# A change to a kernel

A Trainium2 kernel in raw Bass. Each change is traced through the code before it is run; then its result is given, and at the end why.

## The inputs

From the reference program:

~~~python
D_MODEL = 2048
BATCH = 1
SEQ = 256
DEPTH = 1
POOL_WINDOWS = (2, 4, 8, 16)
POOL_GROUPS = 4
POOL_WIDTH = D_MODEL // 2
POOL_GROUP_DIM = POOL_WIDTH // POOL_GROUPS
GLA_HEADS = 4
GLA_KEY_DIM = D_MODEL // 2
GLA_VALUE_DIM = D_MODEL
GLA_HEAD_K = GLA_KEY_DIM // GLA_HEADS
GLA_HEAD_V = GLA_VALUE_DIM // GLA_HEADS
GLA_GATE_RANK = 16
GLA_GATE_TAU = 16.0
GLA_CHUNK = 64
D_FF = -(-8 * D_MODEL // (3 * 256)) * 256
N_BRANCHES = 2
EPS = 1e-6
IN_SIZES = (POOL_WIDTH, GLA_KEY_DIM, GLA_KEY_DIM, GLA_VALUE_DIM, GLA_GATE_RANK, GLA_VALUE_DIM, N_BRANCHES * D_MODEL)
D_IN = sum(IN_SIZES)
DEPTH_2 = 2
MEM_TOKENS = 256
ROPE_THETA = 10000.0
Q_BLOCK = 128
MLA_HEADS = D_MODEL // 256
QK_NOPE_DIM = 128
QK_ROPE_DIM = 64
QK_HEAD_DIM = QK_NOPE_DIM + QK_ROPE_DIM
V_HEAD_DIM = 128
Q_LORA_RANK = D_MODEL // 4
KV_LORA_RANK = D_MODEL // 8
MLA_WIDTH = MLA_HEADS * V_HEAD_DIM
CONV_WIDTH = D_MODEL // 4
CONV_K = 3
MEM_HEADS = 4
MEM_HEAD_DIM = D_MODEL // 16
def setup_inputs(seed=0):
    out = dict(first_inputs(seed))
    for name, value in second_inputs(seed + 1).items():
        if name != "x":
            out[name + "_2"] = value
    return out
def setup_inputs(seed=0):
    import zlib
    import numpy as np
    out = dict(_drawn_inputs(seed))
    spreads = {}
    factors = {'b_branch_gates': 8.0,
     'q_norm_g_2': 8.0,
     'kv_norm_g_2': 8.0,
     'mem_norm_g_2': 8.0,
     'post_norm_g_2': 3.627}
    for name, (base, spread) in spreads.items():
        noise = np.random.default_rng([zlib.crc32(name.encode()), seed]).standard_normal(out[name].shape)
        drawn = base * np.exp(spread * noise) if base else spread * noise
        out[name] = __import__('jax').numpy.asarray(drawn.astype(out[name].dtype))
    for name, factor in factors.items():
        out[name] = (out[name] * factor).astype(out[name].dtype)
    return out
~~~

## The kernel

This version passes the check below. Parts that the changes do not touch are left out, as marked.

~~~python
from contextlib import ExitStack
import numpy as np
import concourse.bass as bass
from concourse import mybir
F32 = mybir.dt.float32
F32R = mybir.dt.float32r
I32 = mybir.dt.int32
ACT = mybir.ActivationFunctionType
ALU = mybir.AluOpType
AX = mybir.AxisListType
T = 256
DM = 2048
# ... lines 13 to 15 left out
NRAW, NSPLIT, AHEAD = 6, 4, 3
# ... lines 17 to 27 left out
def shape_constants():
    c = np.zeros((128, C_END), np.float32)
    c[:, C_ID:C_ID + 128] = np.eye(128, dtype=np.float32)
    for l, m in enumerate(LEVELS):
        for i in range(128):
            ref = (i // (2 * m)) * 2 * m + m - 1
            lo, hi = (ref + 1, i) if i > ref else (i + 1, ref)
            for o in ((l,) if l < 4 else (l, l + 4)):
                c[lo:hi + 1, C_M + o * 128 + i] = 1.0 / 16.0
# ... lines 37 to 45 left out
    for g, w in enumerate((2, 4, 8, 16)):
        for t in range(256):
            lo = max(t + 1 - w, 0)
            pm[lo:t + 1, g, t] = 1.0 / (t + 1 - lo)
# ... lines 50 to 79 left out
    def dve(self, fn, *waits, stage="dve_bg"):
        return self.put("vector", stage, fn, waits)
    def act(self, fn, *waits, stage="act_bg"):
        return self.put("scalar", stage, fn, waits)
# ... lines 84 to 87 left out
class Halves:
    def __init__(self, h, l):
        self.h, self.l, self.ready, self.read = h, l, {}, None
class Group:
    def __init__(self, act, cols, kts, per, fin, gain=None):
        self.act, self.cols, self.kts, self.per, self.fin, self.gain = act, cols, kts, per, fin, gain
        self.n = sum(w for _, w in cols)
        self.renews = ()
def turns(n):
    for _ in range(n):
        yield
def build(nc, a, cst, cpool, gains, out):
    with ExitStack() as ctx:
# ... lines 101 to 114 left out
        RA, RB, RC = 68, 100, 132
        def halves(name, nk, off_h, off_l):
            return Halves(at(name + "h", [128, nk, T], off_h, F32R), at(name + "l", [128, nk, T], off_l, F32R))
        pm = [ctx.enter_context(nc.psum_tensor(f"pm{i}", [128, 2, 512], F32)) for i in range(2)]
        pb = {i: ctx.enter_context(nc.psum_tensor(f"pb{i}", [128, 512], F32)) for i in (4, 5, 6, 7)}
# ... lines 120 to 122 left out
        done = {}
# ... lines 124 to 139 left out
        def pump():
            for g in list(gens):
# ... lines 142 to 155 left out
        def split(ps_view, dst, kt0, n, gname, gi, toks):
            if gname is None:
                h = q.act(lambda e: e.activation(dst.h[:, kt0:kt0 + n, :], ps_view, ACT.Copy), *toks, stage="act_h")
                return q.dve(lambda e: e.tensor_tensor(dst.l[:, kt0:kt0 + n, :], ps_view,
                                                       dst.h[:, kt0:kt0 + n, :].bitcast(F32), ALU.subtract),
                             h, stage="dve_l")
            for j in range(n):
                h = q.act(lambda e, j=j: e.activation(dst.h[:, kt0 + j, :], ps_view[:, j, :], ACT.Copy,
                                                      scale=gcol(gname, gi + j)), *toks, t_gain, stage="act_h")
            for j in range(n):
                l = q.dve(lambda e, j=j: e.scalar_tensor_tensor(
                    dst.l[:, kt0 + j, :], ps_view[:, j, :], gcol(gname, gi + j),
                    dst.h[:, kt0 + j, :].bitcast(F32), ALU.mult, ALU.subtract), h, t_gain, stage="dve_l")
            return l
        def transposes(src, toks, nft, dst, kt0, gname=None, gi=0, free=(), after=None, lead=2):
            pending = None
            yield from turns(lead)
            def evacuate(p):
                b, i, n, t = p
                view = pb[b][:, 0:n * T].rearrange("p (n t) -> p n t", t=T)
                l = split(view, dst, kt0 + i, n, gname, gi + i, (t, *free))
# ... lines 177 to 179 left out
            for i in range(0, nft, 2):
# ... lines 181 to 196 left out
                if after is not None:
                    after(t)
                yield
            evacuate(pending)
        def copy_transposed(src, toks, nft, dst, put, free=(), after=None):
            yield from turns(2)
            for i in range(0, nft, 2):
# ... lines 204 to 215 left out
                c = q.act(lambda e, i=i, n=n, view=view: e.activation(dst(i, n), view, ACT.Copy), t, *free)
# ... lines 217 to 220 left out
        def rstd(parts, n, toks, into):
            width = parts[1]
            s = parts[0]
# ... lines 224 to 243 left out
        def load(j):
            g, kts = slabs[j]
            r = raw[j % NRAW][:, 0:len(kts) * g.n].rearrange("p (k n) -> p k n", n=g.n)
            free = split_done[j - NRAW] if j >= NRAW else None
            o = 0
            for ap, w in g.cols:
                loads[j] = q.dma(f"d_w{j % NRAW}", r[:, :, o:o + w],
                                 ap[kts[0] * 128:(kts[-1] + 1) * 128, :].rearrange("(k p) n -> p k n", p=128), free)
                o += w
        def emit_split(j):
# ... lines 254 to 256 left out
            free = pe_done[j - NSPLIT] if j >= NSPLIT else None
            if g.gain is None:
                th = q.act(lambda e: e.activation(h[:, 0:n], r[:, 0:n], ACT.Copy), loads[j], free, stage="act_w")
                tl = q.dve(lambda e: e.tensor_tensor(l[:, 0:n], r[:, 0:n], h[:, 0:n].bitcast(F32), ALU.subtract),
                           th, stage="dve_w")
            else:
                for i, k in enumerate(kts):
                    s = slice(i * g.n, (i + 1) * g.n)
                    th = q.act(lambda e, s=s, k=k: e.activation(h[:, s], r[:, s], ACT.Copy, scale=gcol(g.gain, k)),
                               loads[j], free, t_gain, stage="act_w")
                for i, k in enumerate(kts):
                    s = slice(i * g.n, (i + 1) * g.n)
                    tl = q.dve(lambda e, s=s, k=k: e.scalar_tensor_tensor(
                        l[:, s], r[:, s], gcol(g.gain, k), h[:, s].bitcast(F32), ALU.mult, ALU.subtract),
                        th, t_gain, stage="dve_w")
# ... lines 272 to 274 left out
        def stream(groups):
# ... lines 276 to 285 left out
            for g in groups:
                until(lambda: pm_free[pair] is not None)
                acc, free = pm[pair], pm_free[pair]
                pm_free[pair] = None
                first, last = g.kts[0], g.kts[-1]
                for i in range(0, len(g.kts), g.per):
# ... lines 292 to 295 left out
                    for m, k in enumerate(kts):
                        until(lambda: k in g.act.ready)
                        def run(e, k=k, m=m, h=h, l=l):
                            s = slice(m * g.n, (m + 1) * g.n)
                            for half in range(2):
                                t = slice(half * 128, half * 128 + 128)
# ... lines 302 to 306 left out
                        tok = q.pe(run, split_done[n], g.act.ready[k], *free, stage="pe_w")
                        free = ()
# ... lines 309 to 311 left out
                g.act.read = tok
# ... lines 313 to 329 left out
        hT = halves("hT", 16, RA, RA + 16)
        rs1 = stat(2)
        ss1 = stat(8)
        def start():
            toks = []
            g = transposes(lambda ft, half: X0[:, half, ft * 128:(ft + 1) * 128], lambda ft: (t_x[ft // 4],), 16, hT, 0,
                           "mix_pre", lead=0, after=lambda t: done.update(x0T=t))
            for i, _ in enumerate(g):
# ... lines 338 to 350 left out
        paT = halves("paT", 8, RC + 32, RC + 40)
        def fin_p(c):
            def fin(acc, tok, free_now):
# ... lines 354 to 356 left out
                for half in range(2):
                    t = q.act(lambda e, half=half: e.activation(
                        p_tm[:, half, c * 512:(c + 1) * 512], acc[:, half, :], ACT.Copy, scale=rs1[:, half:half + 1]),
                        tok, done["rs1"])
                free_now(t)
                yield from turns(2)
                for i in range(2):
# ... lines 364 to 374 left out
                    t2 = q.dve(lambda e, ft0=ft0, b=b: e.tensor_copy(
# ... lines 376 to 382 left out
                    yield from turns(2)
                    t3 = q.pe(run2, t2, done["wp"])
# ... lines 385 to 388 left out
                    done["pool_pe"] = t3
# ... lines 390 to 393 left out
        laH = at("laH", [128, 2, 1024], RB, F32R)
# ... lines 395 to 399 left out
        def constants():
            done["pm"] = q.dma("d_pm", poolM[:, :, :, :].rearrange("p a g t -> p (a g t)"), cpool)
            yield from turns(4)
            done["wp"] = q.dma("d_wp", wpool[:, :, :], a["w_pool"][0].rearrange("g (c p) d -> p (g c) d", p=128))
            yield from turns(4)
# ... lines 405 to 409 left out
            yield from turns(4)
# ... lines 411 to 413 left out
        def fin_g(acc, tok, free_now):
            while "rs1" not in done:
                yield
            for half in range(2):
                t = q.act(lambda e, half=half: e.activation(glr[:, half, :], acc[:, half, 0:16], ACT.Copy,
                                                            scale=rs1[:, half:half + 1]), tok, done["rs1"])
            free_now(t)
            yield from turns(2)
# ... lines 422 to 431 left out
            yield from turns(2)
            tl = []
            for i in range(4):
# ... lines 435 to 441 left out
                lo = la[:, half, c * 512:(c + 1) * 512]
                t2 = q.dve(lambda e, lo=lo, b=b: e.tensor_scalar(lo, pb[b][:, :], 0.0, None, ALU.min), t1)
                tm = latmp[:, i, :]
                t3 = q.dve(lambda e, lo=lo, tm=tm, b=b: e.scalar_tensor_tensor(tm, lo, -2.0, pb[b][:, :],
                                                                               ALU.mult, ALU.add), t2)
                release(b, t3)
                yield
                t4 = q.act(lambda e, tm=tm: e.activation(tm, tm, ACT.Exp, scale=-1.0), t3)
                tl.append((lo, tm, t2, t4))
            yield
            ends = []
            for lo, tm, t2, t4 in tl:
                t5 = q.act(lambda e, tm=tm: e.activation(tm, tm, ACT.Ln, bias=1.0), t4)
                ends.append((lo, tm, t2, t5))
# ... lines 456 to 465 stand in the diff
        HV = [at(f"hv{h}", [128, 2, 512], RC + 8 * h) for h in range(4)]
        HQ = [at(f"hq{h}", [128, 2, T], RC + 8 * h + 4) for h in range(4)]
        HK = [at(f"hk{h}", [128, 2, T], RC + 8 * h + 6) for h in range(4)]
        oTp = [halves(f"oT{h}", 4, RC + 8 * h, RC + 8 * h + 4) for h in range(4)]
        class Heads:
            read = None
            ready = {}
            class part:
                def __init__(self, which):
                    self.which = which
                def __getitem__(self, i):
                    p, k, t = i
                    return (oTp[k // 4].h if self.which == "h" else oTp[k // 4].l)[p, k % 4, t]
# ... lines 479 to 496 left out
        def fin_qk(h):
            def fin(acc, tok, free_now):
# ... lines 499 to 502 left out
                for half in range(2):
                    t = q.act(lambda e, half=half: e.activation(S[:, half, :], acc[:, half, :], ACT.Copy,
                                                                scale=rs1[:, half:half + 1]), tok, done["rs1"], *f)
                free_now(t)
                w = (done["x0T"], done["x0sq"], done["pool_pe"])
# ... lines 508 to 511 left out
                yield from copy_transposed(lambda ft, half: S[:, half, ft * 128:(ft + 1) * 128], (t,), 4,
                                           lambda i, n: (HQ if i == 0 else HK)[h][:, :, :], put, free=w)
                ring4_free[s[0]] = (last[-1],)
            return fin
        def fin_v(h):
            def fin(acc, tok, free_now):
                for half in range(2):
                    t = q.act(lambda e, half=half: e.activation(HV[h][:, half, :], acc[:, half, :], ACT.Copy,
                                                                scale=rs1[:, half:half + 1]), tok, done["rs1"],
                              done["x0T"], done["x0sq"], done["pool_pe"])
# ... lines 522 to 542 left out
        def head(h):
# ... lines 544 to 550 left out
            def decay_exp(b, ft, half, lo, t1):
                ts = slice(half * 128, half * 128 + 128)
                t = q.act(lambda e: e.activation(E[:, ft, lo:lo + 4, ts],
# ... lines 554 to 557 left out
            for ft in range(2):
                for half in range(2):
                    c0 = h * 256 + ft * 128
                    for b, lo, o in ((4, 0, 0), (5, 4, 512 + 512 * half)):
                        def sums(e):
                            e.matmul(pb[b][:, :], laH[:, half, c0:c0 + 128], cM[:, o:o + 512], start=True, stop=False)
# ... lines 564 to 567 left out
                        pending = (b, ft, half, lo, t1)
# ... lines 569 to 580 left out
            yield from turns(2)
            while (b2 := acquire(6, 7)) is None:
                yield
            def levels(e, half, b):
                ts = slice(half * 128, half * 128 + 128)
# ... lines 586 to 590 left out
            def blocks(e):
                for half in range(2):
                    ts = slice(half * 128, half * 128 + 128)
# ... lines 594 to 610 left out
            tm = []
            for half in range(2):
                tm.append(q.dve(lambda e: e.tensor_tensor(TMP[:, half, :], pb[4 + half][:, 0:448], cMask[:, :], ALU.mult),
                                tl[half], done["cM"], done.get("tmp")))
                fr[4 + half] = (tm[half],)
            for l, m in enumerate(LEVELS):
                for half in range(2):
                    v = AT[:, half, :].rearrange("p (b s m) -> p b s m", s=2, m=m)[:, :, 1, :]
                    ta[half] = q.dve(lambda e: e.tensor_tensor(
                        v, v, TMP[:, half, l * 64:l * 64 + 64].rearrange("p (b m) -> p b m", m=m), ALU.add),
                        ta[half], tm[half])
# ... lines 622 to 624 left out
            yield from turns(2)
# ... lines 626 to 655 left out
            if h == 3:
                done["gla_end"] = to
            oT_h = oTp[h]
            oT_h.ready = {}
            lastt = []
            yield from transposes(lambda ft, half: R[:, half, ft * 128:(ft + 1) * 128], lambda ft: on, 4, oT_h, 0,
                                  "gla", 0, free=(to,), after=lastt.append)
            ring4_free[ri] = (lastt[-1],)
# ... lines 664 to 666 left out
        mixT = halves("mixT", 16, RB, RB + 16)
# ... lines 668 to 677 left out
        def biases():
            yield from turns(60)
# ... lines 680 to 683 left out
        def fin_gate(c, br):
# ... lines 685 to 687 left out
            def fin(acc, tok, free_now):
# ... lines 689 to 692 left out
                G = ring4[r]
                for half in range(2):
                    t = q.dve(lambda e, half=half: e.scalar_tensor_tensor(
                        G[:, half, :], acc[:, half, :], rs1[:, half:half + 1], BI[i][:, :], ALU.mult, ALU.add), tok, bt, *f)
                free_now(t)
                yield from turns(2)
                load_bias(n + 2, t)
                t = q.act(lambda e: e.activation(G[:, :, :], G[:, :, :], ACT.Sigmoid), t)
# ... lines 701 to 703 left out
        def fin_branch(c, br):
            def fin(acc, tok, free_now):
                while (c, br) not in gate_in:
                    yield
                r, tg = gate_in[c, br]
                G = ring4[r]
                t = q.dve(lambda e: e.tensor_tensor(G[:, :, :], acc[:, :, :], G[:, :, :], ALU.mult), tok, tg)
                free_now(t)
                if br == 0:
                    done["ga", c] = t
                    return
                yield
                r0, _ = gate_in[c, 0]
                G0 = ring4[r0]
                t = q.dve(lambda e: e.tensor_tensor(G0[:, :, :], G0[:, :, :], G[:, :, :], ALU.add), t, done["ga", c])
                ring4_free[r] = (t,)
# ... lines 720 to 726 stand in the diff
        X = at("X", [128, 2, DM], RC)
        WO = at("WO", [128, 2, DM], RC + 16)
        BC = at("BC", [128, DM], RC + 32)
        MEM = at("MEM", [128, 2, DM], RC + 40)
        memT = halves("memT", 16, RA, RA + 16)
        mkT = [at(f"mkT{l}", [128, 4, T], 200 + 8 * l) for l in range(2)]
        mv = [at(f"mv{l}", [128, 2, 512], 204 + 8 * l) for l in range(2)]
        x2T = halves("x2T", 16, RB, RB + 16)
        def fin_out(c, WOt, BCt, bct, ssq, tag, prior=()):
            def fin(acc, tok, free_now):
                w = []
                while not bct():
                    yield
                for half in range(2):
                    w.append(squares(acc[:, half, :], ssq[:, half * 4 + c:half * 4 + c + 1], tok))
                cs = slice(c * 512, (c + 1) * 512)
                for half in range(2):
                    t = q.dve(lambda e, half=half: e.tensor_tensor(WOt[:, half, cs], acc[:, half, :], BCt[:, cs], ALU.mult),
                              *w, bct(), *[p() for p in prior])
# ... lines 746 to 749 left out
        def residual(tag, WOt, Xt, ssq, xt, dstT, gname, sq_next, rs_next, free, out_dma=False):
# ... lines 751 to 756 left out
            def add(c):
                cs = slice(c * 512, (c + 1) * 512)
                for half in range(2):
                    txs[c, half] = q.dve(lambda e, half=half: e.scalar_tensor_tensor(
                        Xt[:, half, cs], WOt[:, half, cs], r[:, half:half + 1], Xt[:, half, cs], ALU.mult, ALU.add),
# ... lines 762 to 770 left out
            lastt = []
            add(0)
            for c in range(4):
                if c < 3:
                    add(c + 1)
                yield from transposes(lambda ft, half: Xt[:, half, (4 * c + ft) * 128:(4 * c + ft + 1) * 128],
                                      lambda ft: (txs[c, 0], txs[c, 1]), 4, dstT, 4 * c, gname, 4 * c, free=free(),
                                      after=lastt.append, lead=0)
# ... lines 779 to 782 left out
            done["xT", tag] = (lastt[-1], sq[-1])
# ... lines 784 to 786 left out
        def reload_x(w):
            for c in range(4):
                yield from turns(3)
                t = q.dma("d_x", X[:, :, c * 512:(c + 1) * 512], x_in[:, :, c * 512:(c + 1) * 512], *w)
            done["X"] = t
        def mem_prep():
            while ("mix", 3) not in done:
                yield
            yield from turns(8)
            w = (done["yb"], done["mix", 3])
            bcast("bc1", BC, a["norm_mix_post"], *w)
            m_in = a["mem_2"].rearrange("b (h p) d -> p (b h) d", p=128)
            tm = []
            for c in range(4):
# ... lines 801 to 807 stand in the diff
                                free=(hT.read,), lead=2):
                if i < 8:
                    half, c = i // 4, i % 4
                    sq.append(squares(MEM[:, half, c * 512:(c + 1) * 512], ssm[:, half * 4 + c:half * 4 + c + 1], tm[c]))
                i += 1
                yield
            done["rsm"] = rstd((ssm, DM), 4, sq, rsm)
        ssm, rsm = stat(8), stat(2)
        MST = [at(f"mst{i}", [128, 2, 512], 188 + 4 * i) for i in range(2)]
        def fin_mk(l):
            def fin(acc, tok, free_now):
                while "rsm" not in done:
                    yield
                S = MST[l]
                for half in range(2):
                    t = q.act(lambda e, half=half: e.activation(S[:, half, :], acc[:, half, :], ACT.Copy,
# ... lines 824 to 830 left out
        def fin_mv(l):
            def fin(acc, tok, free_now):
                while "rsm" not in done:
                    yield
                for half in range(2):
                    t = q.act(lambda e, half=half: e.activation(mv[l][:, half, :], acc[:, half, :], ACT.Copy,
# ... lines 837 to 844 left out
        fT = [halves("fT0", 12, RA, RA + 12), halves("fT1", 12, RC + 40, RC + 52)]
        BC2 = at("BC2", [128, DM], RA + 24)
# ... lines 847 to 868 left out
        def fin_fup(c, part, kt0):
            def fin(acc, tok, free_now):
# ... lines 871 to 879 left out
                lastt = []
                dst = fT[part % 2]
                if kt0 == 0:
                    dst.ready.clear()
                    dst.free = dst.read
                yield from transposes(lambda ft, half: S[:, half, ft * 128:(ft + 1) * 128], lambda ft: (t,), 4, dst, kt0,
                                      free=(dst.free, memT.read, done["xT", "wo1"][1]), after=lastt.append)
                fst_free[i] = (lastt[-1],)
            return fin
        def fin_down(part, c):
            def fin(acc, tok, free_now):
                cs = slice(c * 512, (c + 1) * 512)
                if part == 0:
                    t = q.act(lambda e: e.activation(facc[:, :, cs], acc[:, :, :], ACT.Copy), tok,
                              *done["xT", "wo1"])
                else:
                    t = q.dve(lambda e: e.tensor_tensor(facc[:, :, cs], acc[:, :, :], facc[:, :, cs], ALU.add),
                              tok, done["facc", c])
                free_now(t)
                done["facc", c] = t
                if part == 2 and c == 0:
                    bcast("bc2", BC2, a["norm_ffn_post"], memT.read, done["xT", "wo1"][1])
                if part == 3:
                    w = []
                    yield
                    for half in range(2):
                        w.append(squares(facc[:, half, cs], ssf[:, half * 4 + c:half * 4 + c + 1], t))
                    for half in range(2):
                        t = q.dve(lambda e, half=half: e.tensor_tensor(facc[:, half, cs], facc[:, half, cs], BC2[:, cs],
                                                                       ALU.mult), *w, done["bc2"])
                    done["ffn", c] = (t, w[-1])
                yield
            return fin
        xT3 = halves("xT3", 16, RB, RB + 16)
        yT = halves("yT", 16, RA, RA + 16)
        qlT = halves("qlT", 4, RA, RA + 16)
        kvT = halves("kvT", 2, RA + 4, RA + 20)
        qT = at("qT", [128, 8, T], RC + 16)
        qTr = at("qTr", [128, 4, T], RC + 24)
        kT = at("kT", [128, 8, T], RC + 28)
        vt = at("vt", [128, 2, 8, 128], RC + 36)
        gates = [at(f"gt{i}", [128, 2, 512], RC + 44 + 4 * i) for i in range(4)]
        S2 = [at(f"s2{i}", [128, 2, 512], RC + 60 + 4 * i) for i in range(2)]
        Pt = [at("P0", [128, 2, T], 4.5), at("P1", [128, 2, T], 6.5)]
        PTt = [at("PT0", [128, 2, T], 8.5), at("PT1", [128, 2, T], 216)]
        kpeT = at("kpeT", [128, T], 10.5)
        kpd = at("kpd", [128, 2, 128], 218)
        rope_o = at("rope_o", [128, 2, 128], 219)
        rtmp = [at(f"rt{i}", [128, 2, 2, 32], 220 + 0.5 * i) for i in range(4)]
        cosT = at("cosT", [128, 2, 32], 222)
        sinT = at("sinT", [128, 2, 32], 222.25)
        invf = at("invf", [128, 32], 222.5)
        WO2 = at("WO2", [128, 2, DM], RC + 16)
# ... lines 933 to 935 left out
        def rope_tables():
            while ("oT", 3) not in done:
                yield
            w = (done["gla_end"],)
# ... lines 940 to 959 left out
            step(lambda e: e.tensor_tensor(nl, n, nh, ALU.subtract))
# ... lines 961 to 984 left out
        def rope(src, dst, heads, toks, free):
# ... lines 986 to 993 left out
            t1 = q.dve(lambda e: e.tensor_tensor(v[1], x2, sb_, ALU.mult))
            q.dve(lambda e: e.tensor_tensor(v[2], x2, cb, ALU.mult))
            t2 = q.dve(lambda e: e.tensor_tensor(v[3], x1, sb_, ALU.mult))
            q.dve(lambda e: e.tensor_tensor(d1, v[0], v[1], ALU.subtract), t1, *free)
            t = q.dve(lambda e: e.tensor_tensor(d2, v[2], v[3], ALU.add), t2)
# ... lines 999 to 1002 left out
        def layer(l):
# ... lines 1004 to 1006 left out
            w_i = a["w_in_2"][l]
            w_q = a["w_uq_2"][l]
            w_kv = a["w_ukv_2"][l]
            w_o = a["w_o_2"][l]
            oq, okv, ogb, ogc, oxi, oqm, ogt = 0, 512, 832, 1344, 1856, 2368, 2880
# ... lines 1012 to 1018 left out
            def prior():
                return (done["prior", l],)
            def fin_ql(acc, tok, free_now):
# ... lines 1022 to 1025 left out
                for half in range(2):
                    t = q.act(lambda e, half=half: e.activation(S[:, half, :], acc[:, half, :], ACT.Copy,
                                                                scale=rs[:, half:half + 1]), tok, rs_tok(), *f, *prior())
# ... lines 1029 to 1032 left out
                lt = []
                yield from transposes(lambda ft, half: S[:, half, ft * 128:(ft + 1) * 128], lambda ft: (t,), 4, qlT, 0,
                                      f"q{l}", 0, free=prior(), after=lt.append)
                s2_free[i] = (lt[-1], w[-1])
            def fin_kv(acc, tok, free_now):
# ... lines 1038 to 1041 left out
                for half in range(2):
                    t = q.act(lambda e, half=half: e.activation(S[:, half, 0:320], acc[:, half, 0:320], ACT.Copy,
                                                                scale=rs[:, half:half + 1]), tok, rs_tok(), *f, *prior())
# ... lines 1045 to 1053 left out
                lt = []
                yield from transposes(lambda ft, half: S[:, half, ft * 128:(ft + 1) * 128], lambda ft: (t,), 2, kvT, 0,
                                      f"kv{l}", 0, free=prior(), after=lt.append)
                s2_free[i] = (lt[-1], w[-1], tr)
# ... lines 1058 to 1060 left out
                yield from copy_transposed(lambda ft, half: kpd[:, half, :], (tr,), 1,
                                           lambda i, n: kpeT[:, :].rearrange("p (o t) -> p o t", o=1), put,
                                           free=(done.get("att_end"),))
            def fin_qm(acc, tok, free_now):
# ... lines 1065 to 1068 left out
                for half in range(2):
                    t = q.act(lambda e, half=half: e.activation(S[:, half, :], acc[:, half, :], ACT.Copy,
                                                                scale=rs[:, half:half + 1]), tok, rs_tok(), *f, *prior())
                free_now(t)
                lt = []
                def put(ft, c, x):
                    ent["qm", ft] = c
                    lt.append(x)
                yield from copy_transposed(lambda ft, half: S[:, half, ft * 128:(ft + 1) * 128], (t,), 4,
                                           lambda i, n: qmT[:, i:i + n, :], put, free=prior())
                s2_free[i] = (lt[-1],)
                spawn(mem_heads())
            def fin_gt(g):
                def fin(acc, tok, free_now):
                    while not need_rs():
                        yield
                    for half in range(2):
                        t = q.act(lambda e, half=half: e.activation(gates[g][:, half, :], acc[:, half, :], ACT.Silu,
                                                                    scale=rs[:, half:half + 1]), tok, rs_tok(), *prior(),
                                  done.get(("gate_free", g)))
                    free_now(t)
                    ent["gate", g] = t
                    yield
                return fin
            def attend(lane, scores, keys, v, scale, gate_ap, gate_key, kt, extra):
# ... lines 1094 to 1097 left out
                P, PT = Pt[lane], PTt[lane]
                parts = scores
                def run(e):
                    for qh in range(2):
                        for n, (ql, kr) in enumerate(parts):
                            ins = e.matmul(pb[bank][:, qh * T:qh * T + T], ql(qh), kr, start=(n == 0),
                                           stop=(n == len(parts) - 1))
# ... lines 1105 to 1109 left out
                t2 = q.dve(lambda e: e.tensor_reduce(mx, sv, AX.X, ALU.max), t1, par_p[lane])
                t2 = q.dve(lambda e: e.tensor_scalar(nb, mx, -scale, None, ALU.mult), t2)
                yield
                for qh in range(2):
                    t3 = q.act(lambda e, qh=qh: e.activation(P[:, qh, :], pb[bank][:, qh * T:qh * T + T], ACT.Exp,
                                                             bias=nb[:, qh:qh + 1], scale=scale,
                                                             accum_out=ls[:, qh:qh + 1]), t2, par_p[lane], *extra)
                yield from turns(2)
# ... lines 1118 to 1126 left out
                t5 = q.pe(turn, t3, *bank_free[b], stage="pe_t")
                yield
                t6 = q.dve(lambda e: e.tensor_copy(PT[:, :, :], pb[b][:, :].rearrange("p (k t) -> p k t", k=2)), t5,
                           *extra)
                release(b, t6)
                yield from turns(2)
# ... lines 1133 to 1135 left out
                            ins = e.matmul(pb[bank][:, qh * 128:qh * 128 + 128], PT[:, kk, qh * 128:qh * 128 + 128], v(kk),
                                           start=(kk == 0), stop=(kk == 1))
                    return ins
                t7 = q.pe(pv, t6)
                while gate_key not in ent:
                    yield
                yield
                ys = P[:, :, 0:128]
                for qh in range(2):
                    t8 = q.dve(lambda e, qh=qh: e.scalar_tensor_tensor(
                        ys[:, qh, :], pb[bank][:, qh * 128:qh * 128 + 128], rl[:, qh:qh + 1], gate_ap[:, qh, :],
                        ALU.mult, ALU.mult), t7, t4, t5, ent[gate_key])
                release(bank, t8)
                yield
                lt = []
                yield from transposes(lambda ft, half: ys[:, half, :], lambda ft: (t8,), 1, yT, kt,
                                      free=(qlT.read, kvT.read), after=lt.append)
                par_p[lane] = lt[-1]
                return t7, t8
            def mem_heads():
                while ("mkT", l) not in done or ("mv", l) not in done:
                    yield
                def one(lane):
                    for h in (lane, lane + 2):
                        hs = slice(h * 128, h * 128 + 128)
                        e7, e8 = yield from attend(
                            lane, [(lambda qh, h=h: qmT[:, h, qh * 128:qh * 128 + 128], mkT[l][:, h, :])],
                            (ent["qm", h], done["mkT", l], done["mv", l]),
                            lambda kk, hs=hs: mv[l][:, kk, hs], 128.0 ** -0.5, gates[3][:, :, hs], ("gate", 3), 12 + h,
                            (done["gla_end"],))
                        ent["mem_end", lane] = e7
                        done["gate_free", 3] = e8
                    ent["mem", lane] = True
# ... lines 1169 to 1172 left out
            def fin_uq(j):
                def fin(acc, tok, free_now):
                    while "rsq" not in ent or done["ropeo_free"] is None or (s := take_s2()) is None:
                        yield
                    ropeo, done["ropeo_free"] = done["ropeo_free"], None
                    i, f = s
                    S = S2[i][:, :, 0:384]
                    for half in range(2):
                        t = q.act(lambda e, half=half: e.activation(S[:, half, :], acc[:, half, 0:384], ACT.Copy,
                                                                    scale=rsq[:, half:half + 1]), tok, ent["rsq"], *f)
                    free_now(t)
                    sv = S.rearrange("p a (h d) -> p a h d", h=2)
                    rv = rope_o[:, :, :].rearrange("p a (h d) -> p a h d", h=2)
                    tr = rope((sv[:, :, :, 128:160], sv[:, :, :, 160:192]), (rv[:, :, :, 0:32], rv[:, :, :, 32:64]), 2,
                              (t,), ropeo)
                    yield
                    lt = []
                    def put(ft, c, x):
                        ent["qT", 2 * j + ft] = c
                        lt.append(x)
                    yield from copy_transposed(lambda ft, half: S[:, half, ft * 192:ft * 192 + 128], (t,), 2,
                                               lambda i, n: qT[:, 2 * j:2 * j + 2, :], put, free=prior())
                    def put2(ft, c, x):
                        ent["qTr", j] = c
                        done["ropeo_free"] = (x,)
                    yield from copy_transposed(lambda ft, half: rope_o[:, half, :], (tr,), 1,
                                               lambda i, n: qTr[:, j:j + 1, :], put2, free=prior())
                    s2_free[i] = (lt[-1], tr)
                return fin
            def fin_ukv(j):
                def fin(acc, tok, free_now):
                    while "rskv" not in ent or (s := take_s2()) is None:
                        yield
                    while ("mem", 0) not in ent or ("mem", 1) not in ent:
                        yield
                    i, f = s
                    S = S2[i]
                    for half in range(2):
                        av = acc[:, half, :].rearrange("p (h d) -> p h d", h=2)
                        t = q.act(lambda e, half=half, av=av: e.activation(
                            S[:, half, 0:256].rearrange("p (h d) -> p h d", h=2), av[:, :, 0:128], ACT.Copy,
                            scale=rskv[:, half:half + 1]), tok, ent["rskv"], *f)
                        t2 = q.act(lambda e, half=half, av=av: e.activation(
                            vt[:, half, 2 * j:2 * j + 2, :], av[:, :, 128:256], ACT.Copy,
                            scale=rskv[:, half:half + 1]), *prior())
                    free_now(t2)
                    ent["v", j] = t2
                    lt = []
                    def put(ft, c, x):
                        ent["kT", 2 * j + ft] = c
                        lt.append(x)
                    yield
                    yield from copy_transposed(lambda ft, half: S[:, half, ft * 128:ft * 128 + 128], (t,), 2,
                                               lambda i, n: kT[:, 2 * j:2 * j + 2, :], put,
                                               free=(ent["mem_end", 0], ent["mem_end", 1], *prior()))
                    s2_free[i] = (lt[-1],)
                    ent["heads"] = 2 * j + 2
                    if j == 0:
                        spawn(heads(0))
                        spawn(heads(1))
                return fin
            def heads(lane):
                for h in range(lane, 8, 2):
                    while ent["heads"] <= h or "kpe" not in ent:
                        yield
                    hs = slice((h % 4) * 128, (h % 4) * 128 + 128)
                    r = slice(64 * (h % 2), 64 * (h % 2) + 64)
# ... lines 1240 to 1250 left out
            def fin_gc(acc, tok, free_now):
# ... lines 1252 to 1254 left out
                for half in range(2):
                    t = q.act(lambda e, half=half: e.activation(S2[i][:, half, :], acc[:, half, :], ACT.Copy,
# ... lines 1257 to 1260 left out
            def fin_xi(acc, tok, free_now):
# ... lines 1262 to 1272 left out
                lt, cp = [], []
                def put(ft, c, x):
                    lt.append(x)
                    cp.append(c)
                fr = (ent["mem_end", 0], ent["mem_end", 1])
                yield from copy_transposed(lambda ft, half: S[:, half, ft * 128:ft * 128 + 128], (t,), 4,
                                           lambda i, n: uT[:, i:i + n, :], put, free=fr)
                s2_free[i] = (lt[-1],)
# ... lines 1281 to 1290 left out
            def fin_gb(acc, tok, free_now):
# ... lines 1292 to 1301 left out
                    yield
                for i in range(0, 4, 2):
                    while (b := acquire(6, 7)) is None:
                        yield
                    def run(e, i=i, b=b):
                        for j in range(2):
                            for half in range(2):
                                ins = e.transpose(pb[b][:, j * T + half * 128:j * T + half * 128 + 128],
                                                  Gt[:, half, (i + j) * 128:(i + j) * 128 + 128], ident[:, :])
                        return ins
                    t1 = q.pe(run, t, *bank_free[b], stage="pe_t")
                    yield
                    cv = cT[:, i:i + 2, :]
                    t2 = q.dve(lambda e, cv=cv, b=b: e.tensor_tensor(
                        cv, pb[b][:, :].rearrange("p (n t) -> p n t", t=T), cv, ALU.mult), t1, ent["conv"])
                    release(b, t2)
                    th = q.act(lambda e, cv=cv, i=i: e.activation(yT.h[:, 8 + i:10 + i, :], cv, ACT.Copy), t2, *prior())
                    tl = q.dve(lambda e, cv=cv, i=i: e.tensor_tensor(
                        yT.l[:, 8 + i:10 + i, :], cv, yT.h[:, 8 + i:10 + i, :].bitcast(F32), ALU.subtract), th)
                    yT.ready[8 + i] = yT.ready[9 + i] = tl
                    done["gate_free", 2] = t1
            out_l = l == 1
            sso = stat(8)
            def fin_o(c):
                inner = fin_out(c, WO2, BC3, lambda: done.get(("bco", l)), sso, f"lay{l}",
                                prior=(lambda: ent["att", 0], lambda: ent["att", 1]))
                def fin(acc, tok, free_now):
                    if c == 0:
                        bcast(("bco", l), BC3, a["post_norm_g_2"][l:l + 1, :], ent["att", 0], ent["att", 1])
                    yield from inner(acc, tok, free_now)
                return fin
            def G(act, w, c0, n, fin, kts, per=2):
                return Group(act, [(w[:, c0:c0 + n], n)], kts, per, fin)
# ... lines 1335 to 1347 stand in the diff
        lanes = [[stat(2) for _ in range(4)] for _ in range(2)]
        def stat2(lane):
            return lanes[lane]
        rs4, ss4 = stat(2), stat(8)
        k16 = list(range(16))
        def G(act, w, c0, n, fin, kts=k16, per=2, gain=None):
            return Group(act, [(w[:, c0:c0 + n], n)], kts, per, fin, gain)
        groups = [G(hT, w_in, o_p + 512 * c, 512, fin_p(c)) for c in range(2)]
        groups.append(G(hT, w_in, o_g, 16, fin_g, per=16))
        for h in range(4):
            groups.append(Group(hT, [(w_in[:, o_q + 256 * h:o_q + 256 * h + 256], 256),
                                     (w_in[:, o_k + 256 * h:o_k + 256 * h + 256], 256)], k16, 2, fin_qk(h)))
            groups.append(G(hT, w_in, o_v + 512 * h, 512, fin_v(h)))
            groups.append(G(hT, w_in, o_r + 512 * h, 512, fin_r(h)))
        w_a, w_b = a["w_branch_a"][0], a["w_branch_b"][0]
        for c in range(4):
            groups.append(G(hT, w_in, o_gl + 512 * c, 512, fin_gate(c, 0)))
            groups.append(G(hT, w_in, o_gl + 2048 + 512 * c, 512, fin_gate(c, 1)))
            groups.append(G(paT, w_a, 512 * c, 512, fin_branch(c, 0), list(range(8))))
            groups.append(G(oT, w_b, 512 * c, 512, fin_branch(c, 1)))
# ... lines 1368 to 1376 left out
        for c in range(4):
            groups.append(G(mixT, w_out, 512 * c, 512,
# ... lines 1379 to 1381 left out
        def out_fin(acc, tok, free_now):
            spawn(residual("wo1", WO, X, ssw, lambda: done["X"], x2T, "ffn_pre", ss2, rs2, lambda: (mixT.read,)))
            yield from f1(acc, tok, free_now)
        last_out.fin = out_fin
        for l in range(2):
            groups.append(G(memT, a["w_mk_2"][l], 0, 512, fin_mk(l), gain=f"mem{l}"))
            groups.append(G(memT, a["w_mv_2"][l], 0, 512, fin_mv(l), gain=f"mem{l}"))
        wg, wu, wd = a["w_ffn_gate"][0], a["w_ffn_up"][0], a["w_ffn_down"][0]
        parts = [(0, 3), (3, 3), (6, 3), (9, 2)]
        def gate_up(part):
            c0, n = parts[part]
            return [g for i in range(n) for g in (
                G(x2T, wg, 512 * (c0 + i), 512, fin_fgate(c0 + i)),
                G(x2T, wu, 512 * (c0 + i), 512, fin_fup(c0 + i, part, 4 * i)))]
        def down(part):
            c0, n = parts[part]
            rows = wd[c0 * 512:(c0 + n) * 512, :]
            return [G(fT[part % 2], rows, 512 * c, 512, fin_down(part, c), list(range(4 * n))) for c in range(4)]
# ... lines 1400 to 1402 left out
        def ffn_fin(acc, tok, free_now):
            spawn(residual("ffn", facc, X, ssf, lambda: None, xT3, "pre0", ss3, rs3, lambda: (x2T.read,)))
            yield from f2(acc, tok, free_now)
            done["prior", 0] = tok
# ... lines 1407 to 1411 left out
        def l0_fin(acc, tok, free_now):
            spawn(residual("lay0", WO2, X, sso0, lambda: None, xT3, "pre1", ss4, rs4, lambda: (xT3.read,)))
            yield from f3(acc, tok, free_now)
            done["prior", 0] = done["prior", 1] = tok
        last_l0.fin = l0_fin
        last_l0.renews = (xT3, yT, qlT, kvT)
# ... lines 1418 to 1428 left out
        def _(sync):
# ... lines 1430 to 1461 left out
~~~

## The check

Each version is built for the chip and then run in the instruction-level simulator with its race detector on. The run must end, and the outputs must be finite and agree with the reference within bounds. A version can fail by a data race, a semaphore race, a deadlock, NaN or inf, wrong values, a read of memory that it has not written, or a refusal by the build. The simulator fills memory that was never written with NaN and refuses most reads of bytes that still belong to an earlier tile.

## Change 1, to the kernel above

~~~diff
--- before.py
+++ after.py
@@ -456,10 +456,19 @@
             yield
             while 7 not in paT.ready:
                 yield
+            yield from turns(2)
+            parts = []
             for i, (lo, tm, t2, t5) in enumerate(ends):
-                half, cs = i // 2, slice((i % 2) * 512, (i % 2) * 512 + 512)
-                t6 = q.dve(lambda e, lo=lo, tm=tm: e.tensor_tensor(lo, lo, tm, ALU.subtract), t2, t5)
-                t7 = q.act(lambda e: e.activation(laH[:, half, cs], lo, ACT.Copy), t6, done["pool_pe"])
+                parts.append((lo, i // 2, slice((i % 2) * 512, (i % 2) * 512 + 512), q.dve(
+                    lambda e: e.tensor_tensor(lo, lo, tm, ALU.subtract), t2, t5)))
+                yield
+            yield from turns(2)
+            th = []
+            for lo, half, cs, t6 in parts:
+                th.append(q.act(lambda e: e.activation(laH[:, half, cs], lo, ACT.Copy), t6, done["pool_pe"]))
+                yield
+            yield from turns(2)
+            for (lo, half, cs, _), t7 in zip(parts, th):
                 t8 = q.dve(lambda e: e.tensor_tensor(laL[:, half, cs], lo, laH[:, half, cs].bitcast(F32), ALU.subtract), t7)
                 yield
             done["la"] = t8
@@ -720,7 +729,7 @@
                 lastt = []
                 yield
                 yield from transposes(lambda ft, half: G0[:, half, ft * 128:(ft + 1) * 128], lambda ft: (t,), 4, mixT,
-                                      4 * c, free=(done["gla_end"],), after=lastt.append)
+                                      4 * c, free=(done["gla_end"],), after=lastt.append, lead=3)
                 ring4_free[r0] = (lastt[-1],)
                 done["mix", c] = lastt[-1]
             return fin
@@ -801,7 +810,7 @@
                 yield from turns(3)
                 tm.append(q.dma(f"d_m{c}", MEM[:, :, c * 512:(c + 1) * 512], m_in[:, :, c * 512:(c + 1) * 512], *w))
             spawn(reload_x(w))
-            yield
+            yield from turns(6)
             sq = []
             i = 0
             for _ in transposes(lambda ft, half: MEM[:, half, ft * 128:(ft + 1) * 128], lambda ft: (tm[ft // 4],), 16, memT, 0,
@@ -1335,13 +1344,13 @@
             k16 = list(range(16))
             gs = [G(xT3, w_i, oq, 512, fin_ql, k16), G(xT3, w_i, okv, 320, fin_kv, k16),
                   G(xT3, w_i, oqm, 512, fin_qm, k16), G(xT3, w_i, ogt + 1536, 512, fin_gt(3), k16)]
-            gs += [G(qlT, w_q, 384 * j, 384, fin_uq(j), list(range(4))) for j in range(4)]
-            gs += [G(xT3, w_i, ogt, 512, fin_gt(0), k16)]
-            gs += [G(kvT, w_kv, 512 * j, 512, fin_ukv(j), [0, 1]) for j in range(4)]
-            gs += [G(xT3, w_i, ogt + 512, 512, fin_gt(1), k16), G(xT3, w_i, ogt + 1024, 512, fin_gt(2), k16),
-                   G(xT3, w_i, ogc, 512, fin_gc, k16), G(xT3, w_i, oxi, 512, fin_xi, k16),
+            uq = [G(qlT, w_q, 384 * j, 384, fin_uq(j), list(range(4))) for j in range(4)]
+            ukv = [G(kvT, w_kv, 512 * j, 512, fin_ukv(j), [0, 1]) for j in range(4)]
+            gt = [G(xT3, w_i, ogt + 512 * j, 512, fin_gt(j), k16) for j in range(3)]
+            gs += [uq[0], gt[0], uq[1], ukv[0], gt[1], uq[2], ukv[1], gt[2], uq[3], ukv[2],
+                   G(xT3, w_i, ogc, 512, fin_gc, k16), ukv[3], G(xT3, w_i, oxi, 512, fin_xi, k16),
                    G(xT3, w_i, ogb, 512, fin_gb, k16)]
-            ko = [12, 13, 14, 15, 0, 1, 2, 3, 4, 5, 6, 7, 8, 9, 10, 11]
+            ko = [12, 13, 14, 15, 0, 1, 2, 3, 4, 5, 8, 9, 10, 11, 6, 7]
             gs += [G(yT, w_o, 512 * c, 512, fin_o(c), ko) for c in range(4)]
             return gs, sso
         qmT = at("qmT", [128, 4, T], RC + 28)
~~~

### Trace

**Step 1. The diff, hunk by hunk.**
- Hunk 1, `fin_g`: one loop over `t6`, `t7`, `t8` becomes three loops with yields. It touches `la` (`lo`), `latmp` (`tm`), `laH`, `laL` and `done["la"]`.
- Hunk 2, `fin_branch`: `lead=3` instead of 2 for the transposes into `mixT`, banks `pb`.
- Hunk 3, `mem_prep`: one `yield` becomes `turns(6)` before the `MEM` transposes into `memT`.
- Hunk 4, `layer`: uq, ukv and gt groups are interleaved. It touches `pm[0/1]`, `S2`, `qlT`, `kvT`, `yT`, `qT`, `kT`, `vt`, `gates`. `ko` puts tiles 6 and 7 last.

**Step 2. Hunk 1, name binding.** The new lambdas bind nothing by default: `lambda e: e.tensor_tensor(lo, lo, tm, ALU.subtract)`. If `put` ran them at the end, all four would see the last `lo`. `put` is left out. The old `t7` lambda already left `half, cs` unbound over four trips, and `sums` in `head` leaves `b, half, c0` unbound. Deferred lookup would give wrong results there, so `put` must take the values at call time. The new lambdas use the same generator variables, current at each call. The local name `parts` hides only the later outer one inside `fin_g`.

**Step 3. Hunk 1, data order.** Trip i=0: `t6` waits for `t2, t5` and writes `la[:,0,0:512]`. i=2 gives half 1, columns 0:512; i=3 gives half 1, columns 512:1024. In loop two, `t7` waits for its own `t6` and for `done["pool_pe"]`. In loop three, `zip(parts, th)` pairs each piece with its own `t7`, and `t8` waits for it. `lo` was written by `t6`, on which `t7` waited, so `t8` has a semaphore chain through ACT. All `tm` reads are now issued before any `laL` write, which only tightens a possible alias. `done["la"] = t8` is still the fourth piece; VectorE is strict FIFO, and the last `t8` stands behind all four `t7`. `done["la"]` appears some turns later. Whether `head` polls for it is in lines 544 to 550, which are left out.

**Step 4. Hunks 2 and 3.** `turns(lead)` only delays emission. `free=(done["gla_end"],)` and `t` are fixed tokens. In `mem_prep`, `free=(hT.read,)` is evaluated when the call is made, now five turns later, so `hT.read` can only be a later read. The `tm` DMA tokens are all present. `reload_x` writes `X`, not `MEM`. Neither hunk removes a wait.

**Step 5. Hunk 4, head inputs.** New order: uq0, gt0, uq1, ukv0, gt1, uq2, ukv1, gt2, uq3, ukv2, gc, ukv3, xi, gb. Heads 2j and 2j+1 need uq j and ukv j. uq0 is three groups ahead of ukv0, uq1 four ahead of ukv1, uq2 four ahead of ukv2, uq3 three ahead of ukv3. `heads` enters h only when `ent["heads"] > h`, which `fin_ukv` sets after its transposes. Gate 0 is streamed before ukv0, and a head polls `while gate_key not in ent`. Lines 1240 to 1250, where the `qT` tokens are fetched, are left out.

**Step 6. Does a head overwrite `qlT` before uq3 reads it?** `yT.h` is RA to RA+16 and `yT.l` is RA+16 to RA+32. `qlT.h` is RA to RA+4, its low half RA+16 to RA+20. So yT tiles 0 to 3 are the bytes of `qlT`, and tiles 4 and 5 those of `kvT`. The guard is `free=(qlT.read, kvT.read)`, the last read emitted so far, evaluated when a head reaches its transposes. Formerly all uq groups came before ukv0. Now uq2 and uq3 come after it, and nothing explicit holds head 0 back. This is a count of turns.

**Step 7. The count.** Pairs of `pm` should alternate (the line is left out): uq0 p1, gt0 p0, uq1 p1, ukv0 p0, gt1 p1, uq2 p0, ukv1 p1, gt2 p0, uq3 p1. `fin_ukv(0)` polls for `("mem", 0)` and `("mem", 1)` before `free_now(t2)`. Each memory lane runs two `attend` calls of roughly 18 turns. From the qm group to the end of ukv0 there are only about 8+2+8+2+1 = 21 slabs. If the memory lanes take longer, ukv0's pair is held, and uq2 cannot start until τ, when the memory heads end. After τ: uq2 2 slabs, ukv1 1, gt2 8; if there is one pump per slab (lines 309 to 311 are left out), uq3 runs at about τ+11 to τ+14. `S2` can add a few turns: ukv0 keeps a slot until about τ+6, and ukv1 needs a slot to free p1, yet p1 is not needed before τ+11 on that count.

**Step 8. Head 0's side.** After τ, `fin_ukv(0)` has a yield, two turns and a transpose round, so heads spawn near τ+5 or τ+6. `attend` then spends about: acquire and score 2, max 1, `turns(2)`, transpose 1, `turns(2)`, gate 1, release 1, transposes `lead` 2 and a yield, some 14 to 18 turns with bank waits. `qlT.read` is sampled after `yield` following `release(bank, t8)`, around τ+17 to τ+20. On that count this is after uq3's group ended, so the token would cover uq3. The margin is a few turns, and not structural.

**Step 9. `kvT`.** Head 4 writes tile 4 over `kvT` tile 0. Lane 0 must finish heads 0 and 2 first, so it samples near τ+50. ukv3 is emitted after uq3, ukv2 (1) and gc (8), around τ+25 to τ+32 if there is one pump per slab. Lane 1 with head 5 is the same. Since `kvT.read` then names ukv3's matmul, the write is ordered behind it.

**Step 10. Slots and stalls.** `fin_uq` tests `ropeo_free` before `take_s2()`, so it never holds a slot while waiting for rope. `fin_ukv` may hold one slot while it polls for memory heads, which use `Pt`, `PTt` and banks, not `S2`. The other slot serves uq1 and uq2. ukv3 between gc and xi returns its slot by itself. No cycle shows, though `take_s2` and parts of gc and xi are left out.

**Step 11. `kT`, `vt`, `ko`.** `kT` shares RC+28 with `qmT`; its copies still wait for `ent["mem_end", 0]` and `[..., 1]`. `vt` and `qT` still wait for `prior()`. The new `ko` holds 0 to 15 once each. With 6 and 7 last, `fin_o` needs `ent["att", …]`; yT.ready for 7 is set in the last `evacuate`, and `attend` returns with no further yield. Accumulation order changes only fp32 rounding.

**Step 12. Forecast.** No certain fault was found. The riskiest access is head 0's write of `yT` tile 0 over `qlT` with uq3 still to come; what closes it is `while ("mem", 0) not in ent …` in `fin_ukv` before `free_now(t2)`, if it delays ukv0 enough to let uq3 be emitted before the head samples `qlT.read`. If the turn count is off, a data race would come first. A pass is expected, with that reserve.

Verdict before the run: it passes the check (chance of passing: 66 in 100).

### Result

The version read memory that it had not written, or went out of bounds.

~~~text
RuntimeError: Attempt to read data for sbuf tensor qlTh_151 (id: 100) accessed memory that's potentially conflicting with
  - yTh_149 (line 104, 
~~~

## Trying a fix

Step 6 found it; step 8's margin does not hold. The message, cut after "line 104,", names `qlTh_151` (id 100) as the tile read and `yTh_149` as the conflicting one. The repair must withhold `qlT.read` until uq3 exists, and likewise `kvT.read` until ukv3.

~~~diff
--- before.py
+++ after.py
@@ -1158,4 +1158,6 @@
                 yield
                 lt = []
+                while (kt < 4 and ("qTr", 3) not in ent) or (4 <= kt < 6 and ("v", 3) not in ent):
+                    yield
                 yield from transposes(lambda ft, half: ys[:, half, :], lambda ft: (t8,), 1, yT, kt,
                                       free=(qlT.read, kvT.read), after=lt.append)
~~~

`("qTr", 3)` and `("v", 3)` are set only after the last reading group was emitted, so `free` then names the final reads. Memory heads use tiles 12 to 15 and skip the wait, so ukv0 is not blocked by it. A waiting head has released both banks and holds no `S2` slot. The risk is a stall through left-out lines of `acquire` or `fin_gc`, or a second fault from the new order. Chance of passing: 82 in 100.

The patched version passed the check.

The run confirms that the unguarded order was the fault. The patch cures it for `qlT`; its `kvT` half was not tested alone, and the patched version was not run on a chip. Heads 0 to 3 wait for `ent["qTr", 3]`, which `fin_uq(3)` sets some turns after uq3's matmuls were emitted, so later than the order requires. That each head passes its own number as `kt` rests on the left-out lines 1240 to 1250. The group order stays.

## Why change 1 failed

`g.act.read = tok` makes `qlT.read` the last read emitted so far, so a wait on it cannot order a write behind a matmul emitted later. Before the change all four uq groups preceded ukv0, whose `fin_ukv(0)` spawns the heads.

A chip would be harmed too (not run): no printed line makes that write wait for the later matmul, whose operand may be yT data.

The trace in hindsight. Steps 6 to 8 found the overlap and the unguarded order, then closed them by counting turns. Step 8's list counts the `lead` turns of the final transposes, but `free=(qlT.read, kvT.read)` is evaluated when `transposes` is called, before them. Without these and without bank waits the list comes to about 10 turns, so the sample can fall as early as τ+15 or τ+16, before the τ+17 that step 8 gives as its earliest. Step 7 put uq3 at τ+11 to τ+14 and set the `S2` delays aside. Yet `until(lambda: pm_free[pair] is not None)` can hold the stream while `fin_uq(2)` or `fin_ukv(1)` wait for a slot; that delays uq3 while heads likely advance. The runs do not show which part of the count failed, nor which group's read met which head's write.

Step 12 named `while ("mem", 0) not in ent` as what closes the access; it holds `fin_ukv(0)` until the memory heads end and does not order head 0's write after uq3. Step 12 also expected a data race first, but the run stopped at a read of `qlTh_151` that conflicts with `yTh_149`.

Step 9 has the same weakness: by `ent["heads"]`, head 4 needs only a value above 4, met by ukv2, while ukv3 still has to read `kvT` under tiles 4 and 5. Its count closed that with nothing structural. The patched version replaces both counts with waits on entries in `ent`.

The list `gs += [uq[0], gt[0], uq[1], ukv[0], ...]` beside the `halves` lines of `yT`, `qlT` and `kvT` showed the danger.

To carry over. When the emission order changes over aliased buffers, check that every reader of the old buffer is emitted before the new writer samples its last-read token, or is ordered before the write by another wait; an estimated turn count does not establish that order.
